# A change to a kernel

A Trainium2 kernel in raw Bass. Each change is traced through the code before it is run; then its result is given, and at the end why.

## The inputs

From the reference program:

~~~python
D_MODEL = 1024
BATCH = 1
SEQ = 128
DEPTH = 2
DEC_BATCH = 1
DEC_SEQ = 256
PAST_LEN = 128
GRID_W = 64
MOD_CHUNKS = 6
EPS = 1e-6
POOL_WIDTH = D_MODEL // 2
POOL_GROUPS = 4
POOL_GROUP_W = POOL_WIDTH // POOL_GROUPS
POOL_WINDOWS = (2, 4, 8, 16)
N_Q_HEADS = 8
N_KV_HEADS = 2
GQA_GROUP = N_Q_HEADS // N_KV_HEADS
HEAD_DIM = 64
ATTN_WIDTH = N_Q_HEADS * HEAD_DIM
KV_WIDTH = N_KV_HEADS * HEAD_DIM
WINDOW = 128
BLOCK = 128
ROPE_BASE = 10000.0
ATTN_SCALE = HEAD_DIM ** -0.5
SSD_HEADS = 16
SSD_HEADDIM = 64
SSD_INNER = SSD_HEADS * SSD_HEADDIM
SSD_GROUPS = 2
HEADS_PER_GROUP = SSD_HEADS // SSD_GROUPS
D_STATE = 128
CONV_W = 5
CHUNK = 128
CONV_CH = SSD_INNER + 2 * SSD_GROUPS * D_STATE
N_BRANCH = 3
D_FF = 4 * D_MODEL
IN_SIZES = (POOL_WIDTH, ATTN_WIDTH, KV_WIDTH, KV_WIDTH, SSD_INNER, CONV_CH, 2 * SSD_HEADS, N_BRANCH * D_MODEL)
IN_COLS = sum(IN_SIZES)
kernel_name = "hybrid_pool_swa_ssd_prefix_dit_step"
~~~

The reference program's inputs, by name, type and shape:

~~~text
x_prompt: float32 [1, 128, 1024]
x_sample: float32 [1, 256, 1024]
cache_k: float32 [1, 2, 128, 2, 64]
cache_v: float32 [1, 2, 128, 2, 64]
state_ssd: float32 [1, 2, 2, 16, 64, 128]
c: float32 [1, 1024]
c_ctx: float32 [1024]
w_mod: float32 [2, 1024, 6144]
b_mod: float32 [2, 6144]
norm1_g: float32 [2, 1024]
norm2_g: float32 [2, 1024]
w_in: float32 [2, 1024, 6944]
pool_w: float32 [2, 4, 128, 128]
pool_scale: float32 [2, 512]
w_pool_o: float32 [2, 512, 1024]
q_norm_g: float32 [2, 64]
k_norm_g: float32 [2, 64]
attn_sink: float32 [2, 8]
w_attn_o: float32 [2, 512, 1024]
conv_w: float32 [2, 5, 1536]
conv_b: float32 [2, 1536]
dt_bias: float32 [2, 2, 16]
a_log: float32 [2, 2, 16]
d_skip: float32 [2, 16]
ssd_norm_g: float32 [2, 1024]
w_ssd_o: float32 [2, 1024, 1024]
w_out: float32 [2, 1024, 1024]
w_mlp1: float32 [2, 1024, 4096]
w_mlp2: float32 [2, 4096, 1024]
~~~

## The kernel

This version passes the check below. Parts that the changes do not touch are left out, as marked.

~~~python
from contextlib import ExitStack
import numpy as np
import concourse.bass as bass
from concourse import mybir
F32 = mybir.dt.float32
F32R = mybir.dt.float32r
ALU = mybir.AluOpType
ACT = mybir.ActivationFunctionType
AX_X = mybir.AxisListType.X
P = 128
D = 1024
KT = D // P
DEPTH = 2
CTX = 128
LAT = 256
T = CTX + LAT
TT = T // P
# ... lines 18 to 27 left out
INNER = 1024
# ... lines 29 to 37 left out
CVW = CTX + 2 + LAT
PPW = 8 + CTX + 8 + LAT + 8
SEG = ((0, CTX), (CTX, T))
STEPS_OF = {"mod1": 1, "mod2": 1, "kvd": 3, "q": 3, "z": 3}
POOL_FILL = (("gpa", 4), ("gpb", 4), ("poa", 2), ("pob", 2))
# ... lines 43 to 60 stand in the diff
        fill = [u for name, n in POOL_FILL + SSD_FILL for u in run(l, name, n)]
        out.append(fill[0])
        for i in range(12):
            out.append(fill[i + 1])
# ... lines 65 to 71 stand in the diff
    return out
ORDER = unit_order()
UNIT = {u: n for n, u in enumerate(ORDER)}
SUMMED = 6
RAW = 8
# ... lines 77 to 79 left out
for _n, (_l, _name, _i) in enumerate(ORDER):
# ... lines 81 to 85 left out
SPLIT_AT = {u: n for n, u in enumerate(SPLIT)}
# ... lines 87 to 112 left out
        elif name in ("poa", "pob", "aoa", "aob"):
# ... lines 114 to 168 left out
def backbone_step(nc, consts, x_prompt, x_sample, cache_k, cache_v, state_ssd, c, c_ctx, w_mod, b_mod, norm1_g,
# ... lines 170 to 192 left out
    with ExitStack() as ctx:
        def sb(name, shape, dt=F32):
            return ctx.enter_context(nc.sbuf_tensor(name, shape, dt))
# ... lines 196 to 198 left out
        def sem(name):
            return ctx.enter_context(nc.semaphore(name))
# ... lines 201 to 203 left out
        xT = sb("xT", [P, KT, T])
# ... lines 205 to 207 left out
        (ahi_all, ahi), (alo_all, alo) = rows_of("ahi"), rows_of("alo")
# ... lines 209 to 215 left out
        xbuf = sb("xbuf", [P, TT, INNER])
# ... lines 217 to 221 left out
        tb = sb("tb", [P, 4, 392])
# ... lines 223 to 228 left out
        modcs = sb("modc", [P, DEPTH, 48, 2])
        coefs = sb("coef", [P, DEPTH, 2, KT, 2])
# ... lines 231 to 234 left out
        bank = [ctx.enter_context(nc.psum_tensor(f"bank{i}", [P, 512], F32)) for i in range(4)]
        seg_ps = ctx.enter_context(nc.psum_tensor("seg_ps", [P, 2, 512], F32))
        y_ps = ctx.enter_context(nc.psum_tensor("y_ps", [P, 2, 512], F32))
        aux = y_ps[:, 1, :]
        ybank = y_ps[:, 0, :]
# ... lines 240 to 242 left out
        ident, upper, lower, ones = const("ident"), const("upper"), const("lower"), const("ones")
# ... lines 244 to 270 left out
        mtmp = tb[:, 2, 0:T]
# ... lines 272 to 276 left out
        adt_slots = tb[:].rearrange("p a b -> p (a b)")[:, 0:6 * P]
        acs_part = tb[:].rearrange("p a b -> p (a b)")[:, 784:784 + 6 * P]
        spread = blo_low[:].rearrange("p k t -> p (k t)")[:, 0:8 * P].rearrange("p (b h i) -> p b h i", b=2, h=4)
        ytmp = tb[:].rearrange("p a b -> p (a b)")[:, 0:512]
# ... lines 281 to 295 left out
        const_loaded, x_loaded, param_loaded, column_loaded = (sem("const_loaded"), sem("x_loaded"), sem("param_loaded"),
                                                               sem("column_loaded"))
        tri_ready, ctrans, csil_ready, c4_ready = (sem("tri_ready"), sem("ctrans"), sem("csil_ready"),
                                                              sem("c4_ready"))
        xtrans, pads_zeroed = sem("xtrans"), sem("pads_zeroed")
# ... lines 301 to 307 stand in the diff
        qkT_done, qkT_ready = sem("qkT_done"), sem("qkT_ready")
        scores_ready, nbias_ready, probs_exp, sexp_ready, probs_ready = (sem("scores_ready"), sem("nbias_ready"),
                                                            sem("probs_exp"), sem("sexp_ready"), sem("probs_ready"))
        sadd_ready = sem("sadd_ready")
        pT_done, pT_ready, pv_done, attn_hi, attn_ready = (sem("pT_done"), sem("pT_ready"), sem("pv_done"),
# ... lines 313 to 338 left out
        kv_out, out_staged, out_stored, ytm_done = sem("kv_out"), sem("out_staged"), sem("out_stored"), sem("ytm_done")
# ... lines 340 to 371 left out
        def tm_cols(i):
            return slice(i * P, (i + 1) * P)
        CV = ((0, P), (CTX + 2, CTX + 2 + P), (CTX + 2 + P, CVW))
        @block.sync
        def _(sp):
            sp.dma_start(cst[:], consts).then_inc(const_loaded, 16)
            sp.dma_start(crow[0:8, :], c_ctx.rearrange("(r p) -> r p", p=P)).then_inc(const_loaded, 16)
            sp.dma_start(crow[8:16, :], c.rearrange("b (r p) -> (b r) p", p=P)).then_inc(const_loaded, 16)
            sp.dma_start(xbuf[:, 0, :], x_prompt.rearrange("b s d -> (b s) d")).then_inc(x_loaded, 16)
            sp.dma_start(xbuf[:, 1:3, :], x_sample.rearrange("b (t s) d -> s (b t) d", s=P)).then_inc(x_loaded, 16)
            def issue(l, name, i, src, width):
                u = UNIT[l, name, i]
                nk = src.shape[0] // P
                if u >= RAW:
                    sp.wait_ge(gemm_step, STEP_ENDS[u - RAW])
# ... lines 387 to 392 left out
            def mod(l, name, i):
                wide(l, name, i, w_mod_r, l * D + (i % 4) * 256, (i // 4 + (4 if name == "mod2" else 0)) * 512)
            def columns_in(l):
                if l:
                    sp.wait_ge(pcol_ready, l)
                for dst, src in ((rows_a[0:60, :], convw_r[l * 60:l * 60 + 60, :]),
# ... lines 399 to 404 left out
                    sp.dma_start(dst, src).then_inc(column_loaded, 16)
            def params_in(l):
                if l:
                    sp.wait_ge(ssd_ready, l * KT)
                for dst, src in ((pw[:], pool_w_r[l * 512:l * 512 + 512, :].rearrange("(g p) d -> p g d", p=P)),
                                 (kvc[:, 0, :], cache_k_r[l * P:l * P + P, :]),
                                 (kvc[:, 1, :], cache_v_r[l * P:l * P + P, :]),
                                 (qg, q_norm_g[l:l + 1, :].to_broadcast([P, 64])),
                                 (kg, k_norm_g[l:l + 1, :].to_broadcast([P, 64])),
                                 (sink, attn_sink[l:l + 1, :].to_broadcast([P, 8])),
                                 (dtb, dtb_r[l:l + 1, :].to_broadcast([P, 32])),
                                 (alog, alog_r[l:l + 1, :].to_broadcast([P, 32])),
                                 (dskip, d_skip[l:l + 1, :].to_broadcast([P, 16]))):
                    sp.dma_start(dst, src).then_inc(param_loaded, 16)
            columns_in(0)
            for i in range(16):
# ... lines 421 to 427 stand in the diff
                        mod(0, "mod2", n)
                for kq in range(4):
                    u = UNIT[l, "kvd", kq]
                    sp.wait_ge(gemm_step, STEP_ENDS[u - RAW])
                    dst = raw[u % RAW].rearrange("p (k n) -> p k n", k=2)
                    src = w_in_r[l * D + kq * 256:l * D + kq * 256 + 256, :].rearrange("(k p) n -> p k n", p=P)
                    sp.dma_start(dst[:, :, 0:256], src[:, :, C_K:C_K + 256]).then_inc(raw_loaded[u % RAW], 16)
                    sp.dma_start(dst[:, :, 256:KVD_COLS], src[:, :, C_DT:C_DT + 32]).then_inc(raw_loaded[u % RAW], 16)
# ... lines 436 to 445 left out
                def load_states(g):
                    for e in range(2):
                        a = (l * 2 + e) * 1024 + g * 512
                        sp.dma_start(stage[:, 1 + e, :].rearrange("p (k n) -> p k n", k=4),
                                     state_r[a:a + 512, :].rearrange("(k p) n -> p k n", p=P)).then_inc(state_loaded, 16)
                def store_states(g):
                    for e in range(2):
                        sp.wait_ge(state_staged, (l * 2 + g) * 2 + e + 1)
                        a = (l * 2 + e) * 1024 + g * 512
                        sp.dma_start(new_state_r[a:a + 512, :].rearrange("(k p) n -> p k n", p=P),
# ... lines 456 to 458 left out
                for r, (load, name, i) in enumerate(rounds):
                    load(name, i)
                    first_mod2("round", r - 1)
                    if r == 0:
                        sp.wait_ge(qkn_ready, l + 1)
                        sp.dma_start(new_k_r[l * P:l * P + P, :], qk[:, 0, 512:640]).then_inc(kv_out, 16)
                        sp.dma_start(new_v_r[l * P:l * P + P, :], val[:, 0, :]).then_inc(kv_out, 16)
                for name, n in SSD_FILL:
                    for i in range(name == "gaa", n):
                        (gate_unit if name in GATES else out_unit)(name, i)
                    if name == "gaa":
                        sp.wait_ge(pmix_done, l * 4 + 4)
                        sp.wait_ge(conv_ready, l * 12 + 12)
                        load_states(0)
                    if name == "aob":
                        store_states(0)
                        sp.wait_ge(state_out, (l * 2 + 1) * 32)
# ... lines 476 to 483 left out
                    for b in range(4):
                        for kh in range(2):
                            tall(l, name, 2 * b + kh, w, l * D + kh * 512, b * 256)
                later = []
# ... lines 488 to 494 stand in the diff
                    q, b, kh = j // 16, (j % 8) // 2, j % 2
                    if j % 16 < 8:
                        tall(l, "mlp", j, w_m1_r, l * D + kh * 512, q * 1024 + b * 256)
                    else:
                        tall(l, "mlp", j, w_m2_r, l * DFF + q * 1024 + kh * 512, b * 256)
                    for n in NEXT_MOD.get(j, ()) if later else ():
# ... lines 501 to 510 stand in the diff
            nc.tensor.transpose(aux[:, 0:16], crow, ident[0:16, 0:16]).then_inc(ctrans, 1)
            pe.wait_ge(x_loaded, 32)
            for k in range(KT):
                if k >= 4:
                    pe.wait_ge(x_mlp, k - 3)
                for t in range(TT):
                    last = nc.tensor.transpose(bank[k % 4][:, tm_cols(t)], xbuf[:, t, tm_cols(k)], ident)
                last.then_inc(xtrans, 1)
            pe.wait_ge(x_mlp, KT)
# ... lines 520 to 522 left out
            for l in range(DEPTH):
                def claim(tile):
# ... lines 525 to 528 left out
                    return bank[b]
# ... lines 530 to 532 left out
                def gemm_cm(name, i, hi, lo, k0, first, last, cols=T):
                    uh, ul = (w.rearrange("p (k n) -> p k n", k=4) for w in halves(UNIT[l, name, i]))
                    for m in range(2):
                        tile = (l, name, 2 * i + m if first and last else i - i % 2 + m)
                        dst = (claim(tile) if first else bank[BANKS[tile][0]])[:, 0:cols]
                        for k in range(4):
                            nc.tensor.matmul(dst, uh[:, k, tm_cols(m)], hi[k0 + k], start=first and k == 0, stop=False)
                            nc.tensor.matmul(dst, uh[:, k, tm_cols(m)], lo[k0 + k], start=False, stop=False)
# ... lines 541 to 554 left out
                def gemm_mod(of, name, i):
# ... lines 556 to 563 left out
                    for k in range(2):
                        a = 60 * (2 * kq + k) + 28 - 4 * n
                        at = 32 * ((2 * kq + k) % 4)
                        ins = nc.tensor.matmul(dst[at:at + 32, :], c4[:, a:a + 32], w[:, k, :], start=i < 2,
                                               stop=i >= (14 if name == "mod1" else 30), skip_group_check=True)
                    ins.then_inc(gemm_step, 1)
                def mod_columns(of, part):
                    n, at = ((4, 384), (8, 416))[part]
                    pe.wait_ge(modrow_ready, of * 2 + part + 1)
                    for j in range(4):
                        ins = nc.tensor.matmul(aux[:, at + 2 * n * j:at + 2 * n * (j + 1)], modrow[:, tm_cols(j)],
                                               comb[:, 0:2 * n], start=True, stop=True, skip_group_check=True)
                    ins.then_inc(modcol_done, 1)
                def row_transposes(of):
                    pe.wait_ge(column_loaded, (of + 1) * 7 * 16)
                    nc.tensor.transpose(aux[:, 0:100], rows_a[:], ident[0:100, 0:100])
                    nc.tensor.transpose(aux[:, 100:148], rows_b[:], ident[0:48, 0:48]).then_inc(ptrans, 1)
                def stats(of, norm, k_range):
                    summed = of or norm
                    for k in k_range:
                        if summed and k == SUMMED - 1:
                            pe.wait_ge(sq_summed, (of * 2 + norm) * (SUMMED - 1))
                        else:
                            pe.wait_ge(sq_ready, (of * 2 + norm) * KT + k + 1)
                        nc.tensor.matmul(ybank[:, 0:T], ones, sq_sum if summed and k < SUMMED else tb[:, k % 2, 0:T],
                                         start=k == (SUMMED - 1 if summed else 0), stop=k == KT - 1).then_inc(sq_used, 1)
                if l == 0:
                    row_transposes(0)
                    for i in range(4):
                        gemm_mod(0, "mod1", i)
                    for k in range(KT):
                        stats(0, 0, (k,))
                        gemm_mod(0, "mod1", 4 + k)
                    for i in range(12, 16):
# ... lines 598 to 604 stand in the diff
                        gemm_mod(0, "mod2", n)
                for kq in range(4):
                    pe.wait_ge(h_ready, l * 2 * KT + 2 * kq + 2)
                    gemm_tm("kvd", kq, KVD_COLS)
                for kq in range(4):
# ... lines 610 to 612 left out
                def x_transposes(j):
# ... lines 614 to 616 left out
                    src = tb[:, 2 + j % 2, 0:CVW] if j < 8 else bc_cm[:, j - 8, :]
                    for t, (a, b) in enumerate(CV):
                        ins = nc.tensor.transpose(seg_ps[:, j % 2, tm_cols(t)], src[:, a:b], ident)
                    ins.then_inc(xtm_done, 1)
                def qk_transposes(tiles):
                    for n in tiles:
# ... lines 623 to 630 left out
                        for i in range(4):
                            src = qk[:, n, tm_cols(i)] if n < TT else kdup[:, i, tm_cols(n - TT)]
                            ins = nc.tensor.transpose(qkT_at[n][:, tm_cols(i)], src, ident)
# ... lines 634 to 643 left out
                def scores(i):
# ... lines 645 to 648 left out
                    for h in range(2):
                        part = slice(64 * h, 64 * h + 64)
# ... lines 651 to 731 left out
                def seg(g, i):
# ... lines 733 to 735 left out
                    for half in range(2):
                        part = slice(64 * g + 32 * half, 64 * g + 32 * half + 32)
# ... lines 738 to 750 left out
                for g in range(2):
# ... lines 752 to 761 left out
                    def yoff(n, t, e, s):
                        single(g, n)
                        a, b = CV[t]
                        nc.tensor.matmul(aux, bc_cm[:, 2 + g, a:b], st[:, s, :], start=True, stop=True).then_inc(aux_done, 1)
# ... lines 766 to 816 left out
                for i in range(4):
                    gemm_cm("gsb", i, ahi, alo, 4 * (i % 2), i % 2 == 0, i % 2 == 1)
                pe.wait_ge(yn_ready, l * TT + TT)
                pe.wait_ge(seg_taken, (l + 1) * 12)
                pe.wait_ge(aux_free, (l + 1) * 26)
                spare = (seg_ps[:, 0, :], seg_ps[:, 1, :], ybank, aux)
                for k in range(KT):
                    if k >= 4:
                        pe.wait_ge(ssd_ready, l * KT + k - 3)
                    for t in range(TT):
                        ins = nc.tensor.transpose(spare[k % 4][:, tm_cols(t)], xbuf[:, t, tm_cols(k)], ident)
                    ins.then_inc(ytrans, 1)
                for b in range(4):
                    for kh in range(2):
                        if b == 0:
                            pe.wait_ge(ssd_ready, l * KT + 4 * kh + 4)
                        gemm_cm("so", 2 * b + kh, ahi, alo, 4 * kh, kh == 0, kh == 1)
                for b in range(4):
                    for kh in range(2):
                        if b == 0:
                            pe.wait_ge(m_ready, l * KT + 4 * kh + 4)
                        gemm_cm("wo", 2 * b + kh, bhi, blo, 4 * kh, kh == 0, kh == 1)
# ... lines 839 to 847 stand in the diff
                        kh = j % 2
                        if j < 8:
                            if j < 2 and q == 0:
                                pe.wait_ge(h_ready, l * 2 * KT + KT + 4 * kh + 4)
# ... lines 852 to 858 left out
                        for n in NEXT_MOD.get(16 * q + j, ()) if later else ():
                            gemm_mod(l + 1, *later[n])
                        if l + 1 < DEPTH and (q, j) == (0, 3):
                            row_transposes(l + 1)
                        if l + 1 < DEPTH and (q, j) == (1, 9):
# ... lines 864 to 878 stand in the diff
            for n, name in enumerate(("ident", "mask1", "mask2")):
                nc.scalar.copy(mask_r[:, n, :], const(name)).then_inc(tri_ready, 1)
            act.wait_ge(ctrans, 1)
            nc.scalar.activation(csil[:].rearrange("p v k -> p (v k)"), aux[:, 0:16], ACT.Silu).then_inc(csil_ready, 1)
            act.wait_ge(csil_ready, 1)
            act.wait_ge(c4_ready, 1)
            nc.scalar.copy(c4[:].rearrange("p (k f) -> p k f", f=60)[:, :, 28:30], csil[:].rearrange("p v k -> p k v"))\
                .then_inc(c4_ready, 1)
            split = [0]
            def weights_to(end):
                while split[0] < end:
# ... lines 890 to 897 left out
                    nc.scalar.copy(dst, src).then_inc(hi_ready, 1)
                    split[0] += 1
            for l in range(DEPTH):
# ... lines 901 to 903 left out
                def done(name, i, m=None, of=l):
                    act.wait_ge(gemm_step, step_end(of, name, i, m))
                def squares(of, norm, k):
                    if norm == 0:
                        act.wait_ge(x_mlp, of * 4 * KT + k + 1)
                    else:
                        act.wait_ge(x_wo, of * KT + k + 1)
                    if k >= 2 and of == norm == 0:
                        act.wait_ge(sq_used, k - 1)
                    elif k >= 2:
                        act.wait_ge(sq_summed, (of * 2 + norm - 1) * (SUMMED - 1) + max(k - 2, 1))
                    nc.scalar.activation(tb[:, k % 2, 0:T], xT[:, k, :], ACT.Square).then_inc(sq_ready, 1)
# ... lines 916 to 925 stand in the diff
                    ins.then_inc(h_hi, 1)
                def mod_rows(of, part):
                    name = ("mod1", "mod2")[part]
                    done(name, (15, 31)[part], of=of)
                    if of == 0 and part == 1:
                        act.wait_ge(pooled_ready, 4)
                    if of * 2 + part:
                        act.wait_ge(modcol_done, of * 2 + part)
                    src = seg_ps[:, part, :] if of else bank[BANKS[of, name, 0][0]][:]
                    nc.scalar.copy(modrow, src).then_inc(modrow_ready, 1)
                def column_copy(of):
                    act.wait_ge(ptrans, of + 1)
                    nc.scalar.copy(pcols[:, of, :], aux[:, 0:148]).then_inc(pcol_ready, 1)
                def root(norm, dst):
                    act.wait_ge(sq_used, KT + (l * 2 + norm) * (KT + 1 - SUMMED))
                    nc.scalar.activation(dst, ybank[:, 0:T], ACT.Sqrt, bias=eps, scale=1.0 / D).then_inc(root_ready, 1)
# ... lines 942 to 947 left out
                root(0, tb[:, 0, 0:T])
# ... lines 949 to 954 left out
                for t in range(TT):
# ... lines 956 to 958 left out
                    nc.scalar.copy(val[:, t, :], src[:, 128:256]).then_inc(qkv_ready, 1)
                    nc.scalar.copy(dtr[:, t * 32:t * 32 + 32], src[:, 256:KVD_COLS]).then_inc(kvd_ready, 1)
                act.wait_ge(dt_step, l * 3 + 2)
                nc.scalar.activation(dte, dta, ACT.Exp, scale=-1.0).then_inc(dt_act, 1)
# ... lines 963 to 968 left out
                for t in range(TT):
                    done("q", 3, t)
                    nc.scalar.activation(rtmp[:, t, 512:640], qk[:, t, 512:640], ACT.Square).then_inc(qksq_ready, 1)
                    nc.scalar.activation(rtmp[:, t, 0:512], bank[BANKS[l, "q", t][0]][:], ACT.Square).then_inc(qksq_ready, 1)
                    nc.scalar.copy(qk[:, t, 0:512], bank[BANKS[l, "q", t][0]][:]).then_inc(qkv_ready, 1)
                def conv_in(b):
                    ahead("xbc", 2 * b + 1)
                    for m in range(2):
# ... lines 977 to 982 left out
                        nc.scalar.copy(cpad[:, j % 2, 4 + CTX:4 + T], src[:, CTX:T]).then_inc(cpad_ready, 1)
                def first_tap(b):
                    for j in (2 * b, 2 * b + 1):
# ... lines 986 to 990 left out
                        nc.scalar.activation(tb[:, 2 + j % 2, 0:CVW], cpad[:, j % 2, 0:CVW], ACT.Identity, bias=convb[:, j:j + 1],
                                             scale=convw[:, 0, j:j + 1]).then_inc(tap_ready, 1)
                def conv_out(b):
                    for j in (2 * b, 2 * b + 1):
                        act.wait_ge(conv_ready, l * 12 + j + 1)
                        dst = tb[:, 2 + j % 2, 0:CVW] if j < 8 else bc_cm[:, j - 8, :]
                        nc.scalar.activation(dst, tb[:, 2 + j % 2, 0:CVW], ACT.Silu).then_inc(silu_ready, 1)
                def x_copies(b):
                    for j in (2 * b, 2 * b + 1):
# ... lines 1000 to 1002 left out
                        nc.scalar.copy(dst, src).then_inc(xtm_ready, 1)
                def pool_in(b):
                    ahead("pool", 2 * b + 1)
                    for m in range(2):
# ... lines 1007 to 1010 left out
                        nc.scalar.copy(pu[:, g, 16 + CTX:16 + T], src[:, CTX:T]).then_inc(pu_ready, 1)
# ... lines 1012 to 1018 left out
                def qk_copies(tiles):
                    for n in tiles:
# ... lines 1021 to 1025 left out
                        nc.scalar.copy(dst, src).then_inc(qkT_ready, 1)
# ... lines 1027 to 1029 left out
                nc.scalar.activation(rsq, ssq, ACT.Sqrt, bias=eps, scale=1.0 / HD).then_inc(qkroot_ready, 1)
# ... lines 1031 to 1053 left out
                def attn_round(i):
                    t, hp = i // 4, i % 4
                    act.wait_ge(pv_done, l * 12 + i + 1)
                    nc.scalar.copy(bhi[4 + hp][:, tm_cols(t)], ybank[:, 384:512]).then_inc(attn_hi, 1)
                def pool_round(g):
                    act.wait_ge(pmix_done, l * 4 + g + 1)
                    src = bank[BANKS[l, "pmix", g][0]]
                    nc.scalar.activation(bhi[g][:, :], src[:, 0:T], ACT.Copy, scale=pscol[:, g:g + 1]).then_inc(pmix_hi, 1)
# ... lines 1062 to 1090 left out
                for i in range(12):
# ... lines 1092 to 1094 left out
                    nc.scalar.copy(probT[:, :, 0:n * P], y_ps[:, :, 0:n * P]).then_inc(pT_ready, 1)
# ... lines 1096 to 1107 left out
                nc.scalar.copy(acs_hi, acsT).then_inc(acsT_ready, 1)
                nc.scalar.activation(acs_part, acsT, ACT.Copy, scale=full_part).then_inc(acsT_ready, 1)
                act.wait_ge(cum_done, l + 1)
                nc.scalar.copy(acs, aux[:, 0:96]).then_inc(acs_ready, 1)
                nc.scalar.activation(eac, aux[:, 0:96], ACT.Exp).then_inc(acs_ready, 1)
                nc.scalar.activation(etot, aux[:, 96:192], ACT.Exp).then_inc(acs_ready, 1)
                act.wait_ge(rem_ready, l + 1)
                nc.scalar.activation(wdec, dtm, ACT.Exp).then_inc(decay_ready, 1)
                def seg_exp(g, i):
# ... lines 1117 to 1121 left out
                    nc.scalar.activation(rows, seg_ps[:].rearrange("p b n -> p (b n)"), ACT.Relu, scale=-1.0).then_inc(seg_taken, 1)
                    act.wait_ge(seg_taken, n)
                    nc.scalar.activation(rows, rows, ACT.Exp, scale=-1.0).then_inc(exp_ready, 1)
                def evac(g, n, dst, signal):
                    act.wait_ge(aux_done, (l * 2 + g) * 13 + n + 1)
                    nc.scalar.copy(dst, aux).then_inc(signal, 1)
# ... lines 1128 to 1155 left out
                for n in range(2):
                    ahead("z", 4 * n + 3)
                    for t in range(TT):
# ... lines 1159 to 1164 left out
                        nc.scalar.activation(dtx[:, i % 2, :], bank[BANKS[l, "z", i][0]][:], ACT.Silu).then_inc(zs_ready, 1)
                for t in range(TT):
                    if t == 2:
                        act.wait_ge(ysq_ready, l * TT + 1)
                    act.wait_ge(yz_ready, l * 6 + 4 + t)
                    nc.scalar.activation(ew[:, t % 2].rearrange("p h i -> p (h i)"), xbuf[:, t, :], ACT.Square,
                                         accum_out=ysum[:, t:t + 1]).then_inc(ysq_ready, 1)
                ahead("gsb", 1)
                act.wait_ge(ysq_ready, (l + 1) * TT)
                nc.scalar.activation(yrs, ysum, ACT.Sqrt, bias=eps, scale=1.0 / INNER).then_inc(yroot_ready, 1)
# ... lines 1175 to 1177 left out
                for k in range(KT):
                    act.wait_ge(ytrans, l * KT + k + 1)
                    spare = (seg_ps[:, 0, :], seg_ps[:, 1, :], ybank, aux)[k % 4]
                    nc.scalar.activation(ahi[k][:, :], spare[:, 0:T], ACT.Copy, scale=ssdcol[:, k:k + 1]).then_inc(ssd_hi, 1)
                for b in range(4):
                    ahead("so", 2 * b + 1)
                    for m in range(2):
                        act.wait_ge(merged_full, l * KT + 2 * b + m + 1)
                        nc.scalar.activation(bhi[2 * b + m][:, :], merged[:, 2 * b + m, :], ACT.Copy, scale=0.5).then_inc(m_hi, 1)
                act.wait_ge(modc_ready, l * 2 + 2)
                nc.scalar.copy(ahi_all[:, :, T:T + 2], modcs[:, l, 24:32, :]).then_inc(shift_hi, 1)
                for b in range(4):
                    ahead("wo", 2 * b + 1)
                    for m in range(2):
                        squares(l, 1, 2 * b + m)
# ... lines 1193 to 1198 stand in the diff
                            mod_rows(l + 1, 0)
                        ahead("mlp", 16 * q + 2 * b + 1)
                        for m in range(2):
                            k = 2 * b + m
                            n = (l * 4 + q) * KT + k
# ... lines 1204 to 1206 left out
                            row = tb[:, 2 + k % 2, 0:T]
                            for v, (c, d) in enumerate(SEG):
                                ins = nc.scalar.activation(row[:, c:d], tb[:, k % 2, c:d], ACT.Relu, bias=hbias[:, k % 2, v:v + 1])
                            ins.then_inc(relu_ready, 1)
                            act.wait_ge(relu_ready, n + 1)
                            nc.scalar.activation(bhi[k][:, :], row, ACT.Square).then_inc(hid_hi, 1)
                        if l + 1 < DEPTH and q == 0 and b == 2:
                            column_copy(l + 1)
                    for b in range(4):
                        ahead("mlp", 16 * q + 8 + 2 * b + 1)
# ... lines 1217 to 1226 stand in the diff
            for k in range(KT):
                dve.wait_ge(xtrans, k + 1)
                nc.vector.tensor_copy(xT[:, k, :], bank[k % 4][:, 0:T]).then_inc(x_mlp, 1)
            split, linked = [0], [0]
            def link(ins):
                linked[0] += 1
                ins.then_inc(dve_link, 1)
                dve.wait_ge(dve_link, linked[0])
            def weights_to(end):
                while split[0] < end:
# ... lines 1237 to 1242 left out
                    nc.vector.tensor_tensor(rest, full, top.bitcast(F32), ALU.subtract).then_inc(lo_ready, 1)
                    split[0] += 1
            for l in range(DEPTH):
                convw, convb, n1col, n2col, pscol, ssdcol, bmcol = columns(l)
                modc, coef = modcs[:, l], coefs[:, l]
                def ahead(name, i):
                    weights_to(split_end(l, name, i))
                def done(name, i, m=None):
                    dve.wait_ge(gemm_step, step_end(l, name, i, m))
                def norm_rows():
                    rstd = tb[:, 0, 0:T]
# ... lines 1254 to 1274 stand in the diff
                    dve.wait_ge(h_hi, (l * 2 + 1) * KT + k + 1)
                    for v, (a, b) in enumerate(SEG):
                        ins = nc.vector.scalar_tensor_tensor(alo[k][:, a:b], xT[:, k, a:b], coef[:, 1, k, v:v + 1],
                                                             ahi[k][:, a:b].bitcast(F32), ALU.mult, ALU.subtract)
                    ins.then_inc(h_ready, 1)
                def modulation(of, part):
                    n1, n2, bm = columns(of)[2], columns(of)[3], columns(of)[6]
                    a, b = ((0, 16), (16, 48))[part]
                    n, at = ((4, 384), (8, 416))[part]
                    dve.wait_ge(modcol_done, of * 2 + part + 1)
                    if part == 0:
                        dve.wait_ge(pcol_ready, of + 1)
                    nc.vector.tensor_tensor(modcs[:, of, a:b, :].rearrange("p (n j) v -> p n j v", j=4),
                                            aux[:, at:at + 8 * n].rearrange("p (j n v) -> p n j v", j=4, v=2),
                                            bm[:, a:b].rearrange("p (n j) -> p n j", j=4).unsqueeze(3)
                                            .to_broadcast([P, n, 4, 2]), ALU.add)\
                        .then_inc(modc_ready, 1)
                    dve.wait_ge(modc_ready, of * 2 + part + 1)
                    gain = (n1, n2)[part]
# ... lines 1294 to 1301 stand in the diff
                    dve.wait_ge(state_out, l * 64)
                for a, b in ((0, 2), (2 + CTX, 4 + CTX), (4 + T, 6 + T)):
                    nc.vector.memset(cpad[:, :, a:b], 0.0).then_inc(pads_zeroed, 1)
                for a, b in ((0, 8), (8 + CTX, 16 + CTX), (16 + T, 24 + T)):
                    nc.vector.memset(pu[:, :, a:b], 0.0).then_inc(pads_zeroed, 1)
                dve.wait_ge(param_loaded, (l + 1) * 9 * 16)
                link(nc.vector.tensor_scalar(nsink, sink, -1.0, None, ALU.mult))
                ahead("kvd", 3)
                def conv(channels):
                    for j in channels:
                        dve.wait_ge(tap_ready, l * 12 + j + 1)
                        row, src = tb[:, 2 + j % 2, 0:CVW], cpad[:, j % 2, :]
                        for w in range(1, CONV_W):
                            ins = nc.vector.scalar_tensor_tensor(row, src[:, w:w + CVW], convw[:, w, j:j + 1], row, ALU.mult, ALU.add)
                            if w < CONV_W - 1:
                                link(ins)
                        ins.then_inc(conv_ready, 1)
                def qk_norm():
                    dve.wait_ge(qksq_ready, (l + 1) * 6)
                    heads = [P, TT, NQK, HD]
                    nc.vector.tensor_reduce(ssq, rtmp.rearrange("p t (h d) -> p t h d", d=HD), AX_X, ALU.add).then_inc(qkss_ready, 1)
                    ahead("xbc", 1)
                    dve.wait_ge(qkroot_ready, l + 1)
                    link(nc.vector.reciprocal(rsq, rsq))
                    qkh = qk.rearrange("p t (h d) -> p t h d", d=HD)
                    for t in range(TT):
                        link(nc.vector.tensor_tensor(qkh[:, t], qkh[:, t], rsq[:, 10 * t:10 * t + 10].unsqueeze(2)
                                                     .to_broadcast([P, NQK, HD]), ALU.mult))
                    for t in range(TT):
# ... lines 1331 to 1352 left out
                def softplus():
                    dve.wait_ge(kvd_ready, (l + 1) * TT)
                    by_t = lambda v: v.rearrange("p (t h) -> p t h", t=TT)
                    wide = lambda v: v.unsqueeze(1).to_broadcast([P, TT, 2 * SH])
                    nc.vector.tensor_tensor(by_t(dtv), by_t(dtr), wide(dtb), ALU.add).then_inc(dt_step, 1)
                    dve.wait_ge(dt_step, l * 3 + 1)
                    nc.vector.scalar_tensor_tensor(dta, dtv, -1.0, dtv, ALU.mult, ALU.max).then_inc(dt_step, 1)
                    dve.wait_ge(dt_act, l * 3 + 1)
                    nc.vector.tensor_scalar(dtw, dte, 1.0, None, ALU.add).then_inc(dt_step, 1)
# ... lines 1362 to 1371 left out
                def slot_columns():
                    nc.vector.tensor_copy(adt_slots.rearrange("p (i s h) -> p i s h", s=8, h=4), adt.rearrange("p (i h) -> p i h", h=4)
                                          .unsqueeze(2).to_broadcast([P, 24, 8, 4])).then_inc(adt_ready, 1)
# ... lines 1375 to 1388 left out
                def head_max(i):
# ... lines 1390 to 1396 left out
                    nc.vector.tensor_tensor(sadd, nbias, sink[:, 2 * hp:2 * hp + 2], ALU.add).then_inc(sadd_ready, 1)
# ... lines 1398 to 1405 left out
                def attn_rest(i):
                    t, hp = i // 4, i % 4
                    dve.wait_ge(attn_hi, l * 12 + i + 1)
                    nc.vector.tensor_tensor(blo[4 + hp][:, tm_cols(t)], ybank[:, 384:512], bhi[4 + hp][:, tm_cols(t)].bitcast(F32),
                                            ALU.subtract).then_inc(attn_ready, 1)
                def pooled(g):
                    dve.wait_ge(pwin_ready, l * 4 + g + 1)
                    a, b = 8, 16 + T
                    nc.vector.scalar_tensor_tensor(pu[:, g, a:b], pwin[:, g % 2, a:b], 1.0 / WINDOWS[g], pu[:, g, a:b],
                                                   ALU.mult, ALU.subtract).then_inc(pooled_ready, 1)
                def pool_rest(g):
                    dve.wait_ge(pmix_hi, l * 4 + g + 1)
                    nc.vector.scalar_tensor_tensor(blo[g][:, :], bank[BANKS[l, "pmix", g][0]][:, 0:T], pscol[:, g:g + 1],
                                                   bhi[g][:, :].bitcast(F32), ALU.mult, ALU.subtract).then_inc(pmix_ready, 1)
# ... lines 1420 to 1469 left out
                nc.vector.tensor_scalar(acs_hi, acs_row.bitcast(F32), keep_col, unit_col, ALU.mult, ALU.add).then_inc(rows_ready, 1)
                dve.wait_ge(rows_ready, l * 2 + 1)
                nc.vector.tensor_scalar(acs_row, acs_row.bitcast(F32), keep_row, unit_row, ALU.mult, ALU.add).then_inc(rows_ready, 1)
                dve.wait_ge(acs_ready, l * 3 + 3)
                nc.vector.tensor_tensor(dtm, aux[:, 96:192], acs, ALU.subtract).then_inc(rem_ready, 1)
                dve.wait_ge(decay_ready, l + 1)
                nc.vector.tensor_tensor(wdec, wdec, dta, ALU.mult).then_inc(wdec_ready, 1)
# ... lines 1477 to 1486 left out
                def next_state(g, n, t, e, src, dst):
# ... lines 1488 to 1490 left out
                    nc.vector.tensor_tensor(st[:, dst, :], st[:, dst, :], aux, ALU.add).then_inc(aux_free, 1)
                def y_diag(g, t):
                    cols = slice(g * 512, g * 512 + 512)
                    dve.wait_ge(xd_ready, (l * 2 + g) * 3 + t + 1)
                    dve.wait_ge(ydiag_done, (l * 2 + g) * 6 + 2 * t + 2)
                    nc.vector.tensor_tensor(xbuf[:, t, cols], xbuf[:, t, cols], ybank, ALU.add).then_inc(y_free, 1)
                    dve.wait_ge(y_free, (l * 2 + g) * 3 + t + 1)
                def y_off(g, n, t, e):
                    cols = slice(g * 512, g * 512 + 512)
                    dve.wait_ge(aux_done, (l * 2 + g) * 13 + n + 1)
                    nc.vector.tensor_tensor(heads(ytmp), heads(aux), per_head(eac, t, e, g), ALU.mult).then_inc(aux_free, 1)
# ... lines 1502 to 1541 left out
                for n in range(2):
                    ahead("z", 4 * n + 3)
                    for t in range(TT):
                        cols = slice(n * 512, n * 512 + 512)
# ... lines 1546 to 1551 left out
                for t in range(TT):
                    nc.vector.tensor_scalar(xbuf[:, t, :], xbuf[:, t, :], yrs[:, t:t + 1], None, ALU.mult).then_inc(yn_ready, 1)
                ahead("gsb", 3)
                for k in range(KT):
                    dve.wait_ge(ssd_hi, l * KT + k + 1)
                    spare = (seg_ps[:, 0, :], seg_ps[:, 1, :], ybank, aux)[k % 4]
                    nc.vector.scalar_tensor_tensor(alo[k][:, :], spare[:, 0:T], ssdcol[:, k:k + 1], ahi[k][:, :].bitcast(F32),
                                                   ALU.mult, ALU.subtract).then_inc(ssd_ready, 1)
                for b in range(4):
                    ahead("so", 2 * b + 1)
                    for m in range(2):
# ... lines 1563 to 1566 left out
                        nc.vector.tensor_tensor(merged[:, k, :], merged[:, k, :], mtmp, ALU.add).then_inc(merged_full, 1)
                        dve.wait_ge(m_hi, l * KT + k + 1)
                        nc.vector.scalar_tensor_tensor(blo[k][:, :], merged[:, k, :], 0.5, bhi[k][:, :].bitcast(F32), ALU.mult,
                                                       ALU.subtract).then_inc(m_ready, 1)
# ... lines 1571 to 1591 left out
                for q in range(4):
                    for b in range(4):
                        ahead("mlp", 16 * q + 2 * b + 1)
                        n = (l * 4 + q) * KT + 2 * b
                        for m in range(2):
# ... lines 1597 to 1601 left out
                            nc.vector.tensor_tensor(tb[:, m, 0:T], psum[:, 0:T], rstd2, ALU.mult).then_inc(scaled_ready, 1)
                        for m in range(2):
                            k = 2 * b + m
                            row = tb[:, 2 + m, 0:T]
                            dve.wait_ge(relu_ready, n + m + 1)
                            nc.vector.tensor_tensor(tb[:, m, 0:T], row, row, ALU.mult).then_inc(hid_sq, 1)
# ... lines 1608 to 1620 left out
        def _(pool):
            pool_links = [0]
            def link(ins):
                pool_links[0] += 1
                ins.then_inc(pool_link, 1)
                pool.wait_ge(pool_link, pool_links[0])
            def square_sum(of, norm):
                for n in range(1, SUMMED):
                    pool.wait_ge(sq_ready, (of * 2 + norm) * KT + n + 1)
                    if n > 1:
                        pool.wait_ge(sq_summed, (of * 2 + norm - 1) * (SUMMED - 1) + n - 1)
                    nc.gpsimd.tensor_tensor(sq_sum, tb[:, 0, 0:T] if n == 1 else sq_sum, tb[:, n % 2, 0:T], ALU.add)\
                        .then_inc(sq_summed, 1)
            for l in range(DEPTH):
# ... lines 1635 to 1651 left out
                def spread_rows(g, i):
                    if i >= 2 or g:
                        pool.wait_ge(seg_done, (l * 2 + g) * 6 + i - 1)
                    nc.gpsimd.tensor_tensor(spread[:, i % 2], acs_col[:, i, :].bitcast(F32).unsqueeze(1).to_broadcast([P, 4, P]),
                                            own_head.unsqueeze(2).to_broadcast([P, 4, P]), ALU.mult).then_inc(spread_ready, 1)
# ... lines 1657 to 1720 left out
~~~

## The check

Each version is built for the chip and then run in the instruction-level simulator with its race detector on. The run must end, and the outputs must be finite and agree with the reference within bounds. A version can fail by a data race, a semaphore race, a deadlock, NaN or inf, wrong values, a read of memory that it has not written, or a refusal by the build. The simulator fills memory that was never written with NaN and refuses most reads of bytes that still belong to an earlier tile.

## Change 1, to the kernel above

~~~diff
--- before.py
+++ after.py
@@ -43,18 +43,19 @@
 SSD_FILL = (("gaa", 4), ("aoa", 2), ("gab", 4), ("aob", 2), ("gsa", 4))
 SSD_SLOTS = ((1, 1, 1, 0, 1, 0, 1, 0, 0, 1, 0, 1, 0), (1, 1, 1, 1, 1, 0, 1, 0, 0, 1, 0, 1, 0))
 MOD_GAP = 4
+MOD_START = 8
 IN_ORDER = [("xbc", 0), ("xbc", 1), ("pool", 0), ("pool", 1), ("xbc", 2), ("xbc", 3), ("pool", 2), ("pool", 3)]
 IN_ORDER += [("xbc", i) for i in range(4, 12)]
 MIX_ROUND = 2
 FIRST_MOD2 = {("pool", 1): range(0, 4), ("pool", 3): range(4, 8), ("xbc", 7): range(8, 12), ("xbc", 11): range(12, 16),
               **{("round", i): range(16 + 2 * i, 18 + 2 * i) for i in range(8)}}
-NEXT_MOD = {6 * n + 5: range(MOD_GAP + 4 * n, MOD_GAP + 4 * n + 4) for n in range(10)}
+NEXT_MOD = {6 * n + 5: range(MOD_GAP + 4 * n, MOD_GAP + 4 * n + 4) for n in range(9)}
 def unit_order():
     def run(l, name, n, first=0):
         return [(l, name, i) for i in range(first, first + n)]
     out = []
     for l in range(DEPTH):
-        out += run(0, "mod1", 16) if l == 0 else run(l, "mod2", MOD_GAP, 32 - MOD_GAP)
+        out += run(0, "mod1", 16) if l == 0 else run(l, "mod2", MOD_START, 32 - MOD_START)
         out += run(l, "kvd", 4) + run(l, "q", 4)
         for name, i in IN_ORDER:
             out += [(l, name, i)] + [(0, "mod2", n) for n in FIRST_MOD2.get((name, i), ()) if l == 0]
@@ -65,7 +66,7 @@
             out += [(0, "mod2", n) for n in FIRST_MOD2.get(("round", i), ()) if l == 0]
         out += fill[13:]
         out += run(l, "z", 8) + run(l, "gsb", 4) + run(l, "so", 8) + run(l, "wo", 8)
-        mods = run(l + 1, "mod1", 16) + run(l + 1, "mod2", 32 - MOD_GAP) if l + 1 < DEPTH else []
+        mods = run(l + 1, "mod1", 16) + run(l + 1, "mod2", 32 - MOD_START) if l + 1 < DEPTH else []
         out += mods[0:MOD_GAP]
         for i in range(64):
             out += run(l, "mlp", 1, i) + [mods[n] for n in NEXT_MOD.get(i, ()) if mods]
@@ -301,7 +302,7 @@
         ptrans, pcol_ready = sem("ptrans"), sem("pcol_ready")
         sq_ready, sq_used, sq_summed = sem("sq_ready"), sem("sq_used"), sem("sq_summed")
         modrow_ready, modcol_done, modc_ready = sem("modrow_ready"), sem("modcol_done"), sem("modc_ready")
-        t_ready, h_hi, h_ready = sem("t_ready"), sem("h_hi"), sem("h_ready")
+        t_ready, h_row, h_hi, h_ready = sem("t_ready"), sem("h_row"), sem("h_hi"), sem("h_ready")
         x_wo, x_mlp = sem("x_wo"), sem("x_mlp")
         qkv_ready, qksq_ready, qkn_ready, qkrot_ready = (sem("qkv_ready"), sem("qksq_ready"), sem("qkn_ready"),
                                                          sem("qkrot_ready"))
@@ -421,7 +422,7 @@
                 mod(0, "mod1", i)
             params_in(0)
             for l in range(DEPTH):
-                for i in range(32 - MOD_GAP, 32 if l else 0):
+                for i in range(32 - MOD_START, 32 if l else 0):
                     mod(l, "mod2", i)
                 def first_mod2(name, i):
                     for n in FIRST_MOD2.get((name, i), ()) if l == 0 else ():
@@ -488,7 +489,7 @@
                 if l + 1 < DEPTH:
                     columns_in(l + 1)
                     params_in(l + 1)
-                    later = [("mod1", i) for i in range(16)] + [("mod2", i) for i in range(32 - MOD_GAP)]
+                    later = [("mod1", i) for i in range(16)] + [("mod2", i) for i in range(32 - MOD_START)]
                     for name, i in later[0:MOD_GAP]:
                         mod(l + 1, name, i)
                 for j in range(64):
@@ -501,10 +502,13 @@
                         mod(l + 1, *later[n])
             sp.wait_ge(state_out, DEPTH * 64)
             sp.wait_ge(kv_out, DEPTH * 32)
-            sp.wait_ge(out_staged, KT)
-            sp.dma_start(y_prompt.rearrange("b s d -> (b s) d"), xbuf[:, 0, :]).then_inc(out_stored, 16)
-            sp.dma_start(y_sample.rearrange("b (t s) d -> s (b t) d", s=P), xbuf[:, 1:3, :]).then_inc(out_stored, 16)
-            sp.wait_ge(out_stored, 32)
+            for b in range(4):
+                cols = slice(b * 256, b * 256 + 256)
+                sp.wait_ge(out_staged, 2 * b + 2)
+                sp.dma_start(y_prompt.rearrange("b s d -> (b s) d")[:, cols], xbuf[:, 0, cols]).then_inc(out_stored, 16)
+                sp.dma_start(y_sample.rearrange("b (t s) d -> s (b t) d", s=P)[:, :, cols], xbuf[:, 1:3, cols])\
+                    .then_inc(out_stored, 16)
+            sp.wait_ge(out_stored, 128)
         @block.tensor
         def _(pe):
             pe.wait_ge(const_loaded, 48)
@@ -598,7 +602,7 @@
                         gemm_mod(0, "mod1", i)
                     mod_columns(0, 0)
                 else:
-                    for i in range(32 - MOD_GAP, 32):
+                    for i in range(32 - MOD_START, 32):
                         gemm_mod(l, "mod2", i)
                 def first_mod2(name, i):
                     for n in FIRST_MOD2.get((name, i), ()) if l == 0 else ():
@@ -839,9 +843,17 @@
                 stats(l, 1, (SUMMED - 1,))
                 later = []
                 if l + 1 < DEPTH:
-                    later = [("mod1", i) for i in range(16)] + [("mod2", i) for i in range(32 - MOD_GAP)]
+                    later = [("mod1", i) for i in range(16)] + [("mod2", i) for i in range(32 - MOD_START)]
                     for name, i in later[0:MOD_GAP]:
                         gemm_mod(l + 1, name, i)
+                def out_transposes(k_range):
+                    for k in k_range:
+                        pe.wait_ge(x_mlp, DEPTH * 4 * KT + k + 1)
+                        if k >= 4:
+                            pe.wait_ge(out_staged, k - 3)
+                        for t in range(TT):
+                            ins = nc.tensor.transpose(spare[k % 4][:, tm_cols(t)], xT[:, k, tm_cols(t)], ident)
+                        ins.then_inc(ytm_done, 1)
                 hx, lx = ([t[:, k, :] for k in range(KT)] for t in (ahi_all, alo_all))
                 for q in range(4):
                     for j in range(16):
@@ -864,15 +876,12 @@
                             mod_columns(l + 1, 0)
                         if l + 1 < DEPTH and (q, j) == (3, 15):
                             stats(l + 1, 0, (SUMMED - 1,))
+                        if l + 1 == DEPTH and q == 3 and j in (11, 13, 15):
+                            out_transposes((j - 11, j - 10))
                 if l + 1 < DEPTH:
                     stats(l + 1, 0, (6, 7))
-            pe.wait_ge(x_mlp, (DEPTH * 4 + 1) * KT)
-            for k in range(KT):
-                if k >= 4:
-                    pe.wait_ge(out_staged, k - 3)
-                for t in range(TT):
-                    ins = nc.tensor.transpose(bank[k % 4][:, tm_cols(t)], xT[:, k, tm_cols(t)], ident)
-                ins.then_inc(ytm_done, 1)
+                else:
+                    out_transposes((6, 7))
         @block.scalar
         def _(act):
             act.wait_ge(const_loaded, 48)
@@ -916,10 +925,13 @@
                 def h_rows(k_range):
                     for k in k_range:
                         act.wait_ge(t_ready, l * KT + k + 1)
+                        row = tb[:, 1 + k % 3, 0:T]
                         for v, (a, b) in enumerate(SEG):
-                            ins = nc.scalar.activation(ahi[k][:, a:b], tb[:, 2 + k % 2, a:b], ACT.Identity,
-                                                       bias=modcs[:, l, k, v:v + 1], scale=coefs[:, l, 0, k, v:v + 1])
-                        ins.then_inc(h_hi, 1)
+                            ins = nc.scalar.activation(row[:, a:b], row[:, a:b], ACT.Identity, bias=modcs[:, l, k, v:v + 1],
+                                                       scale=coefs[:, l, 0, k, v:v + 1])
+                        ins.then_inc(h_row, 1)
+                        act.wait_ge(h_row, l * KT + k + 1)
+                        nc.scalar.copy(ahi[k][:, :], row).then_inc(h_hi, 1)
                 def scaled_hi(k):
                     for v, (a, b) in enumerate(SEG):
                         ins = nc.scalar.activation(ahi[k][:, a:b], xT[:, k, a:b], ACT.Copy, scale=coefs[:, l, 1, k, v:v + 1])
@@ -1193,6 +1205,12 @@
                         scaled_hi(2 * b + m)
                 ahead("mlp", 0)
                 root(1, rstd2)
+                def out_rows(k_range):
+                    for k in k_range:
+                        act.wait_ge(ytm_done, k + 1)
+                        src = (seg_ps[:, 0, :], seg_ps[:, 1, :], ybank, aux)[k % 4]
+                        nc.scalar.copy(xbuf[:, :, tm_cols(k)], src[:, 0:T].rearrange("p (t n) -> p t n", t=TT))\
+                            .then_inc(out_staged, 1)
                 for q in range(4):
                     for b in range(4):
                         if l + 1 < DEPTH and (q, b) == (1, 3):
@@ -1217,10 +1235,10 @@
                         if l + 1 < DEPTH and q == 3:
                             squares(l + 1, 0, 2 * b)
                             squares(l + 1, 0, 2 * b + 1)
-            for k in range(KT):
-                act.wait_ge(ytm_done, k + 1)
-                nc.scalar.copy(xbuf[:, :, tm_cols(k)], bank[k % 4][:, 0:T].rearrange("p (t n) -> p t n", t=TT))\
-                    .then_inc(out_staged, 1)
+                        elif q == 3 and b >= 2:
+                            out_rows((2 * b - 4, 2 * b - 3))
+                if l + 1 == DEPTH:
+                    out_rows(range(4, KT))
         @block.vector
         def _(dve):
             nc.vector.memset(c4[:], 0.0).then_inc(c4_ready, 1)
@@ -1254,21 +1272,18 @@
                     dve.wait_ge(root_ready, l * 2 + 1)
                     link(nc.vector.reciprocal(rstd, rstd))
                     def scaled(k):
-                        nc.vector.tensor_tensor(tb[:, 2 + k % 2, 0:T], xT[:, k, :], rstd, ALU.mult).then_inc(t_ready, 1)
-                    scaled(0)
-                    scaled(1)
+                        nc.vector.tensor_tensor(tb[:, 1 + k % 3, 0:T], xT[:, k, :], rstd, ALU.mult).then_inc(t_ready, 1)
+                    for k in range(3):
+                        scaled(k)
+                    if l == 0:
+                        modulation(0, 0)
                     for k in range(KT):
                         dve.wait_ge(h_hi, l * 2 * KT + k + 1)
-                        row = tb[:, 2 + k % 2, :]
-                        for v, (a, b) in enumerate(SEG):
-                            ins = nc.vector.tensor_scalar(row[:, a:b], row[:, a:b], coef[:, 0, k, v:v + 1], modc[:, k, v:v + 1],
-                                                          ALU.mult, ALU.add)
-                        link(ins)
-                        nc.vector.tensor_tensor(alo[k][:, :], row[:, 0:T], ahi[k][:, :].bitcast(F32), ALU.subtract)\
+                        nc.vector.tensor_tensor(alo[k][:, :], tb[:, 1 + k % 3, 0:T], ahi[k][:, :].bitcast(F32), ALU.subtract)\
                             .then_inc(h_ready, 1)
-                        if k + 2 < KT:
+                        if k + 3 < KT:
                             dve.wait_ge(h_ready, l * 2 * KT + k + 1)
-                            scaled(k + 2)
+                            scaled(k + 3)
                         if k % 2:
                             weights_to(SPLIT_AT[UNIT[l, "kvd", k // 2]] + 1)
                 def scaled_lo(k):
@@ -1294,8 +1309,6 @@
                     s = (8, 32)[part]
                     link(nc.vector.scalar_tensor_tensor(coefs[:, of, part], modcs[:, of, s:s + 8, :], 1.0,
                                                         gain.unsqueeze(2).to_broadcast([P, KT, 2]), ALU.add, ALU.mult))
-                if l == 0:
-                    modulation(0, 0)
                 norm_rows()
                 if l:
                     dve.wait_ge(ssd_ready, l * KT)
~~~

### Trace

1. The diff, hunk by hunk.
 - Constants: `MOD_START = 8` is added, and `NEXT_MOD` goes from 10 to 9 groups.
 - `unit_order`: layer 1 now opens with `mod2` units 24..31 (before: 28..31), and `mods` is 16 + 24 units.
 - Semaphores: `h_row` is new.
 - Sync: the same unit counts, and the final store is cut into four column slices (`xbuf`, `out_staged`, `out_stored`).
 - Tensor: the same unit counts. Output transposes move into the last quarter of the last MLP and write `spare` (seg_ps, ybank, aux) instead of `bank`.
 - Scalar: `h_rows` does the affine in place in `tb[:, 1 + k % 3]` and then copies to `ahi`. `out_rows` reads the spare banks.
 - Vector: `scaled` uses tb rows 1..3, three ahead. `modulation(0, 0)` moves from before `norm_rows()` to inside it, after three `scaled` calls.

2. Unit counts. `NEXT_MOD` has keys 5, 11, ..., 53. Its ranges start at 4 + 4n, so n = 0 gives 4..7 and n = 8 gives 36..39. `later` and `mods` have 16 + 24 = 40 entries, and entries 0..3 go first. All 40 are used once, and `later[39]` exists. Layer 1 then runs 24..31: `run(l, "mod2", MOD_START, 32 - MOD_START)` is 8 units from 24, equal to `range(32 - MOD_START, 32)` on sync and tensor. The stop at `i >= 30` still falls on the last two units. `mod_rows` still waits for units 15 and 31. This closes.

3. Output transposes, counts. `x_mlp` takes 8 increments from the first copies and 32 per layer. Before the last quarter of layer 1 it holds 8 + 32 + 24 = 64, so k needs 65 + k. The wait `DEPTH * 4 * KT + k + 1` is 65 + k. At j = 11, k = 0, 1 need units 8 and 9, which the tensor queue has already issued. At j = 13 it is k = 2, 3. At j = 15, k = 4, 5 also need `out_staged` 1 and 2. Scalar supplies these at b = 2, after `ahead("mlp", 61)`, once `ytm_done` reaches 2; the transposes at j = 11 need only weights up to unit 59, split by Scalar at b = 0. At b = 3 `out_rows((2, 3))` needs the j = 13 transposes, whose weights up to unit 61 were split at b = 1. After the loop the tensor queue does k = 6, 7 and Scalar does 4..7. No cycle appears in these lines.

4. Do the spare banks still have readers when PE writes them? Vector read them in the `ssd_ready` loop, and Scalar with `ssd_hi`, which Vector waited on. `ybank` was last read by `root(1, rstd2)`. The Vector `x_mlp` increments follow MLP products scaled by `rstd2`, and PE waits on `x_mlp` above 64. Slot reuse for k >= 4 waits `out_staged, k - 3`, the read of k - 4. Scalar waits `ytm_done, k + 1`. PE alone writes and Scalar alone reads, each signalled, so the banks close.

5. Final store. Slice b holds k = 2b and 2b + 1, and the wait is `2 * b + 2`, giving 2, 4, 6, 8. Eight DMAs of 16 give 128, the final wait. Slices on both sides are 256 columns, and Scalar writes only later columns of `xbuf` meanwhile, so bytes are disjoint. The earlier PE reads of `xbuf` for `ytrans` precede by a long chain. Closed.

6. tb rows in `h_rows`. k = 0..7 use rows 1, 2, 3, 1, 2, 3, 1, 2, while `rstd` is row 0. Row 1 held the odd squares. The last is k = 7, read by the stats matmul counted in `sq_used`. `root` waits the full `sq_used`, and Vector waits `root_ready`. The Pool reads of row 1 precede through `sq_summed`, which PE waited on. Reuse: `scaled(k + 3)` follows `dve.wait_ge(h_ready, ...)` for k, whose subtraction itself waited `h_hi`, after Scalar's copy. The in-place Scalar result is fenced by `act.wait_ge(h_row, l * KT + k + 1)`. Both rows and counts close.

7. Who writes `coefs` and `modcs` before `h_rows` reads them in layer 0? The reads are `bias=modcs[:, l, k, v:v + 1], scale=coefs[:, l, 0, k, v:v + 1]`, preceded in the function by `act.wait_ge(t_ready, l * KT + k + 1)` alone. The writer is `modulation(0, 0)` on Vector, which waits `modcol_done` 1, writes `modcs` with `modc_ready`, waits, and writes `coefs` through `link`, which signals only `dve_link`.

8. Old order in layer 0: modulation, with the `link` wait on the `coefs` write, then `norm_rows`, then `scaled(0)` incrementing `t_ready`. So `t_ready` 1 implied that both tables had landed. New order: `scaled(0)`, `scaled(1)`, `scaled(2)` raise `t_ready` to 1, 2, 3, and only then does `modulation(0, 0)` start. Scalar at k = 0 waits `t_ready >= 1`, which is met before either table is written. k = 1 and k = 2 are likewise met by 2 and 3. k = 3 is safe, since `scaled(3)` follows `h_ready` after modulation.

9. Could another wait restore the order? Nothing in `h_rows` does: `h_row` is Scalar's own semaphore. `root_ready` precedes modulation on Vector, so it carries no such order either. Lines 949 to 954, which call `h_rows`, are left out. A wait there on `modc_ready` would cover `modcs`, but that increment comes before the `coefs` instruction, so `coefs` would stay unordered. Only a wait tied to that `dve_link` value, or to something later on Vector, would cover it, and no printed line on Scalar has one. The Vector `weights_to` calls inside `norm_rows` also come after k = 1, so a `lo_ready` from there could not serve k = 0.

10. What happens in time? Vector still has `scaled(1)` and `scaled(2)`, two 384-column products, then the `modcol_done` wait and two small instructions before `coefs` exists. Scalar's first affine can start after `scaled(0)`. The Trainium skill's overview says engines run their own streams in parallel and that unsynchronized access to the same memory is a hazard. So the read at k = 0 comes before the write on any ordinary timing. It would take bytes never written, NaN by the fill, and the pair stays unordered whatever the timing.

11. Layer 1: `modulation(1, 0)` is not moved. It stays in the earlier part of Vector's queue, and `norm_rows` follows it, so `t_ready` still covers it. The fault is confined to layer 0, k = 0..2.

12. Weighing. Unit counts, output banks, stores and tb rows close. The moved `modulation(0, 0)` leaves Scalar's reads of `coefs[:, 0, 0]`, and of `modcs` unless an unprinted wait covers them, unordered against Vector's writes. The same fault may surface as unwritten data or NaN, but the missing order is the certain part. The forecast is a data race reported in layer 0's first normalisation.

Verdict before the run: it fails with a data race (chance of passing: 10 in 100).

### Result

The version failed with a data race.

~~~text
RaceCondition: Single-core race (core 0)
WRITE(modc) without proper synchronization with prior op READ(modc) which is Activation instruction #18, but this WRITE is only synchronized with Activation instructions through #16.
Prior Instruction I-9922 : ACT Activation wait:S[t_ready]>=1 out=[dt.float32@tb_set+392:[[1568, 128], [1, 128]]] in=[dt.float32@tb_set+392:[[1568, 128], [1, 128]], dt.float32@modc_set:[[192, 128], [1, 1]], dt.float32@coef_set:[[64, 128], [1, 1]], 0] func=ActivationFunctionType.Identity 
Current Instruction I-12492 : DVE TensorTensor wait:S[pcol_ready]>=1 out=[dt.float32@modc_set:[[192, 128], [1, 32]]] in=[dt.float32@y_ps_set+896:[[1024, 128], [2, 4], [8, 4], [1, 2]], dt.float32@pcol_set+100:[[296, 128], [1, 16], [0, 2]]] op=AluOpType.add  update:S[modc_ready]++1
~~~

## Trying a fix

Steps 7 to 9 found this fault. I-9922 is Scalar's k = 0 affine after `t_ready` >= 1, and I-12492 is Vector's `modcs` write in `modulation(0, 0)`, now after three `scaled` calls. The repair must signal the later `coefs` write, which covers both tables, and make `h_rows` wait for it.

~~~diff
--- before.py
+++ after.py
@@ -303,4 +303,5 @@
         sq_ready, sq_used, sq_summed = sem("sq_ready"), sem("sq_used"), sem("sq_summed")
         modrow_ready, modcol_done, modc_ready = sem("modrow_ready"), sem("modcol_done"), sem("modc_ready")
+        coef_ready = sem("coef_ready")
         t_ready, h_row, h_hi, h_ready = sem("t_ready"), sem("h_row"), sem("h_hi"), sem("h_ready")
         x_wo, x_mlp = sem("x_wo"), sem("x_mlp")
@@ -924,4 +925,5 @@
                     nc.scalar.activation(tb[:, k % 2, 0:T], xT[:, k, :], ACT.Square).then_inc(sq_ready, 1)
                 def h_rows(k_range):
+                    act.wait_ge(coef_ready, l * 2 + 1)
                     for k in k_range:
                         act.wait_ge(t_ready, l * KT + k + 1)
@@ -1308,6 +1310,8 @@
                     gain = (n1, n2)[part]
                     s = (8, 32)[part]
-                    link(nc.vector.scalar_tensor_tensor(coefs[:, of, part], modcs[:, of, s:s + 8, :], 1.0,
-                                                        gain.unsqueeze(2).to_broadcast([P, KT, 2]), ALU.add, ALU.mult))
+                    nc.vector.scalar_tensor_tensor(coefs[:, of, part], modcs[:, of, s:s + 8, :], 1.0,
+                                                   gain.unsqueeze(2).to_broadcast([P, KT, 2]), ALU.add, ALU.mult)\
+                        .then_inc(coef_ready, 1)
+                    dve.wait_ge(coef_ready, of * 2 + part + 1)
                 norm_rows()
                 if l:
~~~

`coef_ready` rises once per modulation: 1 for layer 0 part 0 and 3 for layer 1 part 0, matching `l * 2 + 1`. Vector waits for its own increment, so `modcs` and `coefs` have both landed. The old order already needed modulation before `t_ready`, so Scalar's modulation inputs must precede `h_rows` and no cycle should arise. One semaphore is added. A second fault, hidden in the moved output transposes or tb rows, is the main risk. Chance of passing: 87 in 100.

The patched version passed the check.

The run confirms that the tables are now ordered before `h_rows`; the patched version was not run on a chip. The patch cures the fault and keeps the three early `scaled` calls. It gives up only Scalar's start before the tables exist. The count 3 for layer 1, and the place of Scalar's modulation inputs, rested on left-out lines. No run tested the output hunks alone.

## Why change 1 failed

The rule is the checker's: two engines' accesses to the same bytes, at least one of them a write, need an order through semaphores. Before the change, modulation and its `link` wait stood ahead of `scaled(0)`, so `t_ready` carried the order for both tables.

On a chip the values could be wrong: the overview page of the Trainium skill calls unsynchronised access to the same memory a real hazard, and Scalar could use stale tables (not run).

The trace in hindsight. The forecast was right, and step 8 decided it.

Step 9 rightly left open whether lines 949 to 954 held another wait; the message shows that none ordered the read. Step 10's order also fits, since the read is the prior operation; the NaN it foresaw was not reported. Step 11 rests on a left-out line, because the call of `modulation(1, 0)` is not printed. The patched version leaves the output path of steps 3 to 5 and the tb rows of step 6 as they were and passed, so those closings hold in the simulator.

To carry over. When a write of a table is moved later in one engine's stream, list the other engines' reads that relied on an earlier semaphore of that stream, and check whether that semaphore is now raised before the write.
